# A change to a kernel

A Trainium2 kernel in raw Bass. Each change is traced through the code before it is run; then its result is given, and at the end why.

## The inputs

From the reference program:

~~~python
D_MODEL = 1024
BATCH = 1
SEQ = 256
DEPTH = 2
HEAD_DIM = 64
BLOCK_Q = 128
ROPE_THETA = 500000.0
ROPE_DIMS = HEAD_DIM // 4
EPS = 1e-6
SGU_GROUPS = 4
SGU_WIDTH = SGU_GROUPS * HEAD_DIM
SGU_CHUNK = 128
SB_HEADS = 4
SB_WIDTH = SB_HEADS * HEAD_DIM
NSA_HEADS = 4
NSA_WIDTH = NSA_HEADS * HEAD_DIM
NSA_KV = 6 * HEAD_DIM
CMP_LEN = 32
CMP_STRIDE = 16
CMP_HIDDEN = 256
SEL_LEN = 64
SEL_TOPN = 16
WINDOW = 512
FORCE_SCORE = 1e4
N_BRANCH = 3
IN_WIDTHS = (2 * SGU_WIDTH, SB_WIDTH, SB_WIDTH, SB_WIDTH, NSA_WIDTH, NSA_KV, 3 * NSA_HEADS, N_BRANCH * D_MODEL)
C_IN = sum(IN_WIDTHS)
IN_SPLITS = tuple(int(v) for v in np.cumsum(IN_WIDTHS)[:-1])
D_FF = 2752
N_EXPERTS = 8
TOP_K = 2
D_FF_EXPERT = 3584
MOE_TOKEN_BLOCK = 512
kernel_name = "hybrid_sgu_stickbreak_nsa_moe"
_drawn_inputs = setup_inputs
def setup_inputs(seed: int = 0) -> dict:
    key = jax.random.key(seed)
    ks = jax.random.split(key, 24)
    n_dense = (DEPTH + 1) // 2
    n_moe = DEPTH // 2
    nrm = lambda k, shape, sc: jax.random.normal(k, shape, jnp.float32) * sc
    return {
        "x": nrm(ks[0], (BATCH, SEQ, D_MODEL), 1.0),
        "norm1_g": 1.0 + nrm(ks[1], (DEPTH, D_MODEL), 0.02),
        "w_in": nrm(ks[2], (DEPTH, D_MODEL, C_IN), D_MODEL ** -0.5),
        "sgu_norm_g": 1.0 + nrm(ks[3], (DEPTH, SGU_WIDTH), 0.02),
        "sgu_w": nrm(ks[4], (DEPTH, SGU_GROUPS, SGU_CHUNK, SGU_CHUNK), SGU_CHUNK ** -0.5),
        "sgu_b": 1.0 + nrm(ks[5], (DEPTH, SGU_GROUPS, SGU_CHUNK), 0.1),
        "cmp_pos": nrm(ks[6], (DEPTH, 2, CMP_LEN, HEAD_DIM), 0.02),
        "cmp_w1": nrm(ks[7], (DEPTH, 2, CMP_LEN * HEAD_DIM, CMP_HIDDEN), (CMP_LEN * HEAD_DIM) ** -0.5),
        "cmp_w2": nrm(ks[8], (DEPTH, 2, CMP_HIDDEN, HEAD_DIM), CMP_HIDDEN ** -0.5),
        "w_branch": nrm(ks[9], (DEPTH, N_BRANCH, SB_WIDTH, D_MODEL), SB_WIDTH ** -0.5),
        "w_out": nrm(ks[10], (DEPTH, D_MODEL, D_MODEL), D_MODEL ** -0.5),
        "norm2_g": 1.0 + nrm(ks[11], (DEPTH, D_MODEL), 0.02),
        "ffn_w_gate": nrm(ks[12], (n_dense, D_MODEL, D_FF), D_MODEL ** -0.5),
        "ffn_w_up": nrm(ks[13], (n_dense, D_MODEL, D_FF), D_MODEL ** -0.5),
        "ffn_w_down": nrm(ks[14], (n_dense, D_FF, D_MODEL), D_FF ** -0.5),
        "router_w": nrm(ks[15], (n_moe, D_MODEL, N_EXPERTS), D_MODEL ** -0.5),
        "moe_w_gate": nrm(ks[16], (n_moe, N_EXPERTS, D_MODEL, D_FF_EXPERT), D_MODEL ** -0.5),
        "moe_w_up": nrm(ks[17], (n_moe, N_EXPERTS, D_MODEL, D_FF_EXPERT), D_MODEL ** -0.5),
        "moe_w_down": nrm(ks[18], (n_moe, N_EXPERTS, D_FF_EXPERT, D_MODEL), D_FF_EXPERT ** -0.5),
        "final_norm_g": 1.0 + nrm(ks[19], (D_MODEL,), 0.02),
    }
def setup_inputs(seed=0):
    import zlib
    import numpy as np
    out = dict(_drawn_inputs(seed))
    spreads = {}
    factors = {'sgu_norm_g': 3.771, 'cmp_pos': 3.598, 'final_norm_g': 2.834}
    for name, (base, spread) in spreads.items():
        noise = np.random.default_rng([zlib.crc32(name.encode()), seed]).standard_normal(out[name].shape)
        drawn = base * np.exp(spread * noise) if base else spread * noise
        out[name] = __import__('jax').numpy.asarray(drawn.astype(out[name].dtype))
    for name, factor in factors.items():
        out[name] = (out[name] * factor).astype(out[name].dtype)
    return out
~~~

## The kernel

This version passes the check below. Parts that the changes do not touch are left out, as marked.

~~~python
from contextlib import ExitStack
import concourse.bass as bass
from concourse import mybir
F32 = mybir.dt.float32
F32R = mybir.dt.float32r
I32 = mybir.dt.int32
U32 = mybir.dt.uint32
ALU = mybir.AluOpType
ACT = mybir.ActivationFunctionType
AX_X = mybir.AxisListType.X
P = 128
LAYERS = 2
D = 1024
T = 256
TT = T // P
# ... lines 16 to 27 left out
EXPERTS = 8
# ... lines 29 to 43 left out
MOE_UNITS = EXPERTS * PER_EXPERT
def bc(ap, axis, n):
    a = ap.unsqueeze(axis)
    shape = list(a.shape)
    shape[axis] = n
    return a.broadcast_to(shape)
def hybrid_trunk(nc, x, norm1_g, w_in, sgu_norm_g, sgu_w, sgu_b, cmp_pos, cmp_w1, cmp_w2, w_branch, w_out,
                 norm2_g, ffn_w_gate, ffn_w_up, ffn_w_down, router_w, moe_w_gate, moe_w_up, moe_w_down,
                 final_norm_g, rope, out):
    ctx = ExitStack()
    with ctx:
        def sb(name, shape, dt=F32):
            return ctx.enter_context(nc.sbuf_tensor(name, shape, dt))
        def sem(name):
            return ctx.enter_context(nc.semaphore(name))
# ... lines 59 to 66 left out
        ident = sb("ident", [P, P])
        ones = sb("ones", [P, P])
        later = sb("later", [P, P])
        before = sb("before", [P, P])
# ... lines 71 to 77 left out
        psum = ctx.enter_context(nc.psum_tensor("psum", [P, 8, 512], F32))
# ... lines 79 to 109 left out
        with ExitStack() as own:
            def mb(name, shape, dt=F32):
                return own.enter_context(nc.sbuf_tensor(name, shape, dt))
            pick = mb("pick", [P, EXPERTS + 1, TT, P])
            spread = mb("spread", [P, EXPERTS, T])
# ... lines 115 to 123 left out
            gated = mb("gated", [P, EXPERTS, TT, P])
            slot_no = mb("slot_no", [P, P])
            rw = mb("rw", [P, KC, EXPERTS])
            lg = mb("lg", [P, TT, EXPERTS])
            top_v = mb("top_v", [P, TT, 8])
            top_i = mb("top_i", [P, TT, 8], U32)
            top_f = mb("top_f", [P, TT, 2])
            ex = mb("ex", [P, TT, 2])
            hit = mb("hit", [P, 2, TT, EXPERTS])
            gate = mb("gate", [P, TT, EXPERTS])
            chosen = mb("chosen", [P, TT, EXPERTS])
            place = mb("place", [P, TT, EXPERTS])
            most = mb("most", [P, 1])
            most_i = mb("most_i", [P, 1], I32)
# ... lines 138 to 145 left out
        landed = [sem(f"landed{n}") for n in range(RAW)]
        hi_ready, lo_ready, unit_used = sem("hi_ready"), sem("lo_ready"), sem("unit_used")
        x_landed = [sem(f"x_landed{t}") for t in range(TT)]
        rope_landed, rw_landed = sem("rope_landed"), sem("rw_landed")
        posb_landed, w2_landed, sguw_landed, sgug_landed = sem("posb_landed"), sem("w2_landed"), sem("sguw_landed"), sem("sgug_landed")
        w1_landed = sem("w1_landed")
        gain_landed = sem("gain_landed")
        consts, pool_step, eps_ready = sem("consts"), sem("pool_step"), sem("eps_ready")
        sq_ready, rt_ready, hn_ready, hnT_done, xT_hi_ready, xT_ready = (
            sem("sq_ready"), sem("rt_ready"), sem("hn_ready"), sem("hnT_done"), sem("xT_hi_ready"), sem("xT_ready"))
        dve_step, act_sum, tile0_done = sem("dve_step"), sem("act_sum"), sem("tile0_done")
        sbT_ready, tokA_ready, tokB_ready, uv_ready = sem("sbT_ready"), sem("tokA_ready"), sem("tokB_ready"), sem("uv_ready")
        roped, dup_ready, kTp_done, kT_ready = sem("roped"), sem("dup_ready"), sem("kTp_done"), sem("kT_ready")
        qTp_done, qT_ready, sguTp_done, sguT_ready, sguT_cut = sem("qTp_done"), sem("qT_ready"), sem("sguTp_done"), sem("sguT_ready"), sem("sguT_cut")
        gate_copied, gates_ready = sem("gate_copied"), sem("gates_ready")
        z_done, zs_ready, soft_ready, lb_ready, sp_ready, sp_cut = sem("z_done"), sem("zs_ready"), sem("soft_ready"), sem("lb_ready"), sem("sp_ready"), sem("sp_cut")
        btw_done, arg_ready, aT_exp, aT_ready, yb_done, yb_hi = sem("btw_done"), sem("arg_ready"), sem("aT_exp"), sem("aT_ready"), sem("yb_done"), sem("yb_hi")
        small_T, small_T_ready = sem("small_T"), sem("small_T_ready")
        blk_ready, ck_done, hc_ready, hcT_done, hcT_ready, kc_done, kc_ready = (
            sem("blk_ready"), sem("ck_done"), sem("hc_ready"), sem("hcT_done"), sem("hcT_ready"), sem("kc_done"), sem("kc_ready"))
        vsq_ready, vrt_ready, vn_ready, mix_done, ya_ready, yaT_done, ya_hi = (
            sem("vsq_ready"), sem("vrt_ready"), sem("vn_ready"), sem("mix_done"), sem("ya_ready"), sem("yaT_done"), sem("ya_hi"))
        gsig = sem("gsig")
        s_done, sm_ready, p_exp, p_ready, pT_done, pT_ready, av_done, av_added, yc_ready, yc_hi, y_ready = (
            sem("s_done"), sem("sm_ready"), sem("p_exp"), sem("p_ready"), sem("pT_done"), sem("pT_ready"),
            sem("av_done"), sem("av_added"), sem("yc_ready"), sem("yc_hi"), sem("y_ready"))
        br_done, br_used, merged, mg_hi, mg_ready, h_mixed = (
            sem("br_done"), sem("br_used"), sem("merged"), sem("mg_hi"), sem("mg_ready"), sem("h_mixed"))
        f_silu_ready, f_hid_ready, f_hi_ready, f_lo_ready, h_ffn = (
# ... lines 175 to 180 stand in the diff
        e_silu_ready, e_hid_ready, e_T, eT_hi_ready, eT_ready = (
            sem("e_silu_ready"), sem("e_hid_ready"), sem("e_T"), sem("eT_hi_ready"), sem("eT_ready"))
        y_e_ready, scatter_done, h_added, rest_step = (
            sem("y_e_ready"), sem("scatter_done"), sem("h_added"), sem("rest_step"))
        out_ready, stored = sem("out_ready"), sem("stored")
        def load_unit(sp, u, src, i=0, every=0, parts=P):
            if u >= RAW:
                sp.wait_ge(lo_ready, i * every + (u - RAW + 1))
            n = 1
            for s in src.shape[1:]:
                n *= s
            dst = raw[0:parts, u % RAW, 0:n]
            if len(src.shape) == 3:
                dst = dst.rearrange("p (a b) -> p a b", a=src.shape[1])
            sp.dma_start(dst, src).then_inc(landed[u % RAW], 16)
# ... lines 196 to 227 left out
        def _(sp):
# ... lines 229 to 284 left out
            def expert_stream(start):
                expert_units(start - 2, 0, True)
                with sp.Fori(1, EXPERTS) as i:
                    expert_units(start - 2, i, False)
                for half in range(2):
                    r = 512 * (STEPS - 1) + 256 * half
                    load_unit(sp, start + MOE_UNITS - 2 + half,
                              moe_w_down[0, EXPERTS - 1, r:r + 256, :].rearrange("(k p) n -> p k n", p=P))
            expert_stream(MOE_U)
            sp.wait_ge(most_ready, 1)
            with sp.If(sp.value_load(most_i[0:1, 0:1], min_val=0, max_val=T) > CAPACITY):
# ... lines 296 to 301 left out
        def _(pool):
            steps = [0]
            def step(ins):
                steps[0] += 1
                ins.then_inc(pool_step, 1)
                pool.wait_ge(pool_step, steps[0])
            def load_gain(n, vector):
                if n:
                    pool.wait_ge(hn_ready, 4 * n)
                pool.dma_start(gain[:, :], vector.partition_broadcast(P)).then_inc(gain_landed, 16)
            load_gain(0, norm1_g[0])
            nc.gpsimd.memset(eps[:, :], EPS).then_inc(eps_ready, 1)
            nc.gpsimd.memset(ident[:, :], 0.0)
            nc.gpsimd.memset(ones[:, :], 1.0)
            nc.gpsimd.memset(later[:, :], 1.0)
            nc.gpsimd.memset(before[:, :], 1.0)
            nc.gpsimd.memset(cmp_mask[:, :, :], 0.0)
            step(nc.gpsimd.memset(causal[:, :, :], 0.0))
            nc.gpsimd.affine_select(out=ident[:, :], in_=ident[:, :], compare_op=ALU.not_equal, fill=1.0, base=0,
# ... lines 321 to 323 left out
            nc.gpsimd.affine_select(out=before[:, :], in_=before[:, :], compare_op=ALU.is_gt, fill=0.0, base=0,
# ... lines 325 to 332 left out
            for L in range(LAYERS):
# ... lines 334 to 344 left out
                for t in range(TT):
                    kv = tok[:, t, 512:896].rearrange("p (k c) -> p k c", k=6)
                    nc.gpsimd.tensor_copy(dup[:, t, 0:2, :].rearrange("p k (a c) -> p k a c", a=2), bc(kv[:, 0:2, :], 2, 2))
                    last = nc.gpsimd.tensor_copy(dup[:, t, 2:4, :].rearrange("p k (a c) -> p k a c", a=2), bc(kv[:, 2:5:2, :], 2, 2))
                last.then_inc(dup_ready, 1)
                for buffer, written, cut in ((att[:, :, :], sp_ready, sp_cut), (sc, aT_exp, aT_ready)):
                    pool.wait_ge(written, L + 1)
                    for diagonal in (buffer[:, :, 0:P], buffer[:, :, 2 * P:3 * P]):
                        last = nc.gpsimd.affine_select(out=diagonal, in_=diagonal, compare_op=ALU.is_gt, fill=0.0, base=0,
                                                       pattern=[[0, HEADS], [1, P]], channel_multiplier=-1)
                    last.then_inc(cut, 1)
                    if cut is sp_cut:
                        pool.wait_ge(sguT_ready, L + 1)
                        nc.gpsimd.affine_select(out=sgu_T[:, :, :], in_=sgu_T[:, :, :], compare_op=ALU.is_ge, fill=0.0, base=0,
                                                pattern=[[0, 4], [1, P]], channel_multiplier=-1).then_inc(sguT_cut, 1)
                pool.wait_ge(ck_done, 2 * L + 1)
                pool.dma_start(w1, cmp_w1[L, 1].rearrange("(c p) n -> p c n", p=P)).then_inc(w1_landed, 16)
                load_gain(2 * L + 1, norm2_g[L])
                if L == 0:
                    load_gain(2, norm1_g[1])
            load_gain(4, final_norm_g)
            pool.wait_ge(h_mixed, 4)
            pool.dma_start(rw[:, :, :], router_w[0].rearrange("(k p) e -> p k e", p=P)).then_inc(rw_landed, 16)
            nc.gpsimd.memset(pick[:, EXPERTS, :, :], 0.0)
            nc.gpsimd.iota(slot_no[:, :], pattern=[[1, P]], base=0, channel_multiplier=0,
                           allow_small_or_imprecise_dtypes=True).then_inc(consts, 1)
            def copies(half):
                pool.wait_ge(spread_ready, 4 * half + 4)
                if half:
                    pool.wait_ge(scatter_done, EXPERTS)
                nc.gpsimd.tensor_copy(spread_e[:, :], spread[:, 0, :]).then_inc(spread_e_ready, 1)
                with pool.Fori(1, EXPERTS) as i:
                    pool.wait_ge(scatter_done, i + EXPERTS * half)
                    nc.gpsimd.tensor_copy(spread_e[:, :], spread[:, i, :]).then_inc(spread_e_ready, 1)
            copies(0)
            pool.wait_ge(most_ready, 1)
            with pool.If(pool.value_load(most_i[0:1, 0:1], min_val=0, max_val=T) > CAPACITY):
                copies(1)
        @block.scalar
        def _(act):
            at = [0]
# ... lines 386 to 572 left out
            nc.scalar.activation(ex[:, :, 0], ex[:, :, 1], ACT.Exp).then_inc(ex_ready, 1)
            def expert_pass(half, start):
                e0, s0 = EXPERTS * half, EXPERTS * STEPS * half
# ... lines 576 to 607 left out
                with act.Fori(1, EXPERTS) as i:
                    expert(i, False)
                values(0, e0 + EXPERTS - 1, start + MOE_UNITS - 1)
            expert_pass(0, MOE_U)
            act.wait_ge(most_ready, 1)
            with act.If(act.value_load(most_i[0:1, 0:1], min_val=0, max_val=T) > CAPACITY):
# ... lines 614 to 618 left out
        def _(dve):
# ... lines 620 to 622 left out
            def step(ins):
                done[0] += 1
                ins.then_inc(dve_step, 1)
                dve.wait_ge(dve_step, done[0])
# ... lines 627 to 631 left out
            def norm(n, ready):
                dve.wait_ge(gain_landed, 16 * (n + 1))
                for t in range(TT):
                    dve.wait_ge(rt_ready, 2 * n + t + 1)
                    step(V.reciprocal(rstd[:, t:t + 1], rstd[:, t:t + 1]))
                    for a in range(0, D, 512):
                        V.scalar_tensor_tensor(out=hn[:, t, a:a + 512], in0=h[:, t, a:a + 512], scalar=rstd[:, t:t + 1],
                                               in1=gain[:, a:a + 512], op0=ALU.mult, op1=ALU.mult).then_inc(ready, 1)
# ... lines 640 to 648 left out
            def add_tile(t, psum_bank):
                return V.tensor_tensor(h[:, t, :].rearrange("p (b n) -> p b n", b=2), h[:, t, :].rearrange("p (b n) -> p b n", b=2),
                                       psum[:, psum_bank:psum_bank + 2, :], ALU.add)
            for L in range(LAYERS):
# ... lines 653 to 665 left out
                for k, (c0, stride, count) in enumerate(((256, HD, 4), (512, 2 * HD, 3))):
                    grp = tok[:, :, c0:c0 + stride * count].rearrange("p t (h c) -> p t h c", h=count)
                    x1, x2 = grp[:, :, :, 0:8], grp[:, :, :, 8:16]
                    cos, nsin, sin = (bc(rope_sb[:, :, a, :], 2, count) for a in range(3))
                    b1, b2 = tmp[:, 0, :, 0:count, :], tmp[:, 1, :, 0:count, :]
                    V.tensor_tensor(b1, x2, nsin, ALU.mult)
                    step(V.tensor_tensor(b2, x1, sin, ALU.mult))
                    V.tensor_tensor(x1, x1, cos, ALU.mult)
                    step(V.tensor_tensor(x2, x2, cos, ALU.mult))
                    V.tensor_tensor(x1, x1, b1, ALU.add)
                    last = V.tensor_tensor(x2, x2, b2, ALU.add)
                    if k:
                        last.then_inc(roped, 1)
                    else:
                        step(last)
                split_to(base + 8)
                dve.wait_ge(uv_ready, L + 1)
                for t in range(TT):
                    last = V.tensor_tensor_reduce(out=att[:, t, 0:256], in0=uv[:, t, 256:512], in1=uv[:, t, 256:512], scale=1.0, scalar=0.0,
                                                  op0=ALU.mult, op1=ALU.add, accum_out=small[:, t:t + 1])
                last.then_inc(vsq_ready, 1)
                dve.wait_ge(z_done, L + 1)
                V.tensor_scalar(sc, psum[:, 4:8, 0:384], SCALE, None, ALU.mult).then_inc(zs_ready, 1)
                split_to(base + 10)
                dve.wait_ge(soft_ready, 3 * L + 3)
                step(V.scalar_tensor_tensor(out=att[:, :, :], in0=sc, scalar=0.0, in1=att[:, :, :], op0=ALU.max, op1=ALU.add))
# ... lines 692 to 694 left out
                for half in range(2):
                    rows = slice(HD * half, HD * half + HD)
                    for c8 in range(2):
                        src = kT[rows, 0:2, :].rearrange("p v (m l) -> p v l m", l=16)[:, :, half:16:2, c8:c8 + CMP_M]
                        pos = posT[rows, 32 * L:32 * L + 32].rearrange("p (v c) -> p v c", v=2)[:, :, 8 * c8:8 * c8 + 8]
                        last = V.tensor_tensor(blk[rows, :, 8 * c8:8 * c8 + 8, :], src, bc(pos, 3, CMP_M), ALU.add)
                last.then_inc(blk_ready, 1)
                dve.wait_ge(vrt_ready, L + 1)
                step(V.reciprocal(small[:, 4:6], small[:, 2:4]))
                dve.wait_ge(sgug_landed, 16 * (L + 1))
                for t in range(TT):
                    last = V.scalar_tensor_tensor(out=uv[:, t, 256:512], in0=uv[:, t, 256:512], scalar=small[:, 4 + t:5 + t],
                                                  in1=sgu_g[:, :], op0=ALU.mult, op1=ALU.mult)
# ... lines 708 to 714 left out
                for t in range(TT):
                    last = V.tensor_tensor(uv[:, t, 256:512].rearrange("p (g d) -> p g d", g=4), mix[:, t, :, :],
                                           bc(biasT[:, L, :], 2, HD), ALU.add)
                step(last)
                V.tensor_tensor(uv[:, :, 0:256], uv[:, :, 0:256], uv[:, :, 256:512], ALU.mult).then_inc(ya_ready, 1)
# ... lines 720 to 724 left out
                def scores(n):
                    dve.wait_ge(s_done, 3 * L + n + 1)
                    step(V.tensor_tensor(sc, psum[:, 4:8, 0:384], bc(causal[:, :, :].rearrange("p b k -> p (b k)"), 1, HEADS), ALU.add))
                    V.tensor_reduce(small[:, 40:44], sc[:, :, 0:P], AX_X, ALU.max)
                    step(V.tensor_reduce(small[:, 44:48], sc[:, :, P:3 * P], AX_X, ALU.max))
                    V.tensor_scalar(small[:, 48:56], small[:, 40:48], -SCALE, None, ALU.mult).then_inc(sm_ready, 1)
                def weights(n, branch):
                    dve.wait_ge(p_exp, 3 * L + n + 1)
                    dve.wait_ge(gsig, L + 1)
                    step(V.reciprocal(small[:, 128:136], small[:, 56:64]))
                    g = small[:, 16:40].rearrange("p (t h b) -> p t h b", t=TT, b=3)[:, :, :, branch]
                    step(V.tensor_tensor(small[:, 136:144].rearrange("p (t h) -> p t h", t=TT), small[:, 128:136].rearrange("p (t h) -> p t h", t=TT), g, ALU.mult))
                    V.tensor_tensor(sc[:, :, 0:P], sc[:, :, 0:P], bc(small[:, 136:140], 2, P), ALU.mult)
                    V.tensor_tensor(sc[:, :, P:3 * P], sc[:, :, P:3 * P], bc(small[:, 140:144], 2, 2 * P), ALU.mult).then_inc(p_ready, 1)
# ... lines 739 to 753 left out
                V.tensor_tensor(ysum.rearrange("p a t -> p (a t)"), ysum.rearrange("p a t -> p (a t)"), psum[:, 2, :], ALU.add).then_inc(av_added, 1)
                dve.wait_ge(s_done, 3 * L + 3)
                pcf = pc[:, :, :, :, :].rearrange("p a t j m -> p (a t j) m")
                for half in range(2):
                    last = V.tensor_tensor(pc[:, half, :, :, :], psum[:, half, 0:64].rearrange("p (t j m) -> p t j m", t=TT, j=2)[:, :, :, 0:CMP_M],
                                           bc(cmp_mask[:, :, :], 2, 2), ALU.add)
                step(last)
                step(V.tensor_reduce(small[:, 144:152], pcf, AX_X, ALU.max))
                step(V.tensor_scalar(small[:, 152:160], small[:, 144:152], NEG / 10, None, ALU.max))
                V.tensor_tensor(pcf, pcf, bc(small[:, 152:160], 2, CMP_M), ALU.subtract).then_inc(sm_ready, 1)
                dve.wait_ge(p_exp, 3 * L + 3)
                step(V.tensor_reduce(small[:, 160:168], pcf, AX_X, ALU.add))
                step(V.tensor_scalar(small[:, 168:176], small[:, 160:168], 1e-30, None, ALU.max))
                step(V.reciprocal(small[:, 176:184], small[:, 168:176]))
                for half in range(2):
                    g = small[:, 16:40].rearrange("p (t j a b) -> p t j a b", t=TT, j=2, b=3)[:, :, :, half, 0]
                    last = V.tensor_tensor(small[:, 184 + 4 * half:188 + 4 * half].rearrange("p (t j) -> p t j", t=TT),
                                           small[:, 176 + 4 * half:180 + 4 * half].rearrange("p (t j) -> p t j", t=TT), g, ALU.mult)
                step(last)
                V.tensor_tensor(pcf, pcf, bc(small[:, 184:192], 2, CMP_M), ALU.mult).then_inc(p_ready, 1)
                def merge(n, b):
# ... lines 775 to 780 left out
                    V.tensor_tensor(g, g, psum[:, 4 + b, :], ALU.mult).then_inc(br_used, 1)
                    dve.wait_ge(br_used, 12 * L + 4 * n + b + 1)
                    if n:
                        last = V.tensor_tensor(m, m, g, ALU.add)
                        if n == 2:
                            last.then_inc(merged, 1)
                        else:
                            step(last)
# ... lines 789 to 802 left out
                V.tensor_tensor(ysum.rearrange("p a t -> p (a t)"), ysum.rearrange("p a t -> p (a t)"), psum[:, 2, :], ALU.add).then_inc(yc_ready, 1)
# ... lines 804 to 823 left out
                if L == 0:
                    transposed_lo(1, 4)
                    def group(g, i, par, w=512):
# ... lines 827 to 830 left out
                        V.tensor_tensor(f_hid[:, 0:w], f_silu[:, 0:w], psum[:, 5 + 2 * par, 0:w], ALU.mult).then_inc(f_hid_ready, 1)
# ... lines 832 to 845 left out
                            split_lo(dve, u + 2, i, 6)
                    at[0] = FFN_U + 28
                    for g in (9, 10):
                        split_to(FFN_U + 3 * g + 1)
                        group(g, 0, g % 2)
                        split_to(FFN_U + 3 * g + 2)
                        low(g, 0, g % 2)
                        split_to(FFN_U + 3 * g + 3)
                    split_to(MIX1_U)
                    dve.wait_ge(tile0_done, 2)
                    add_tile(0, 0).then_inc(h_ffn, 1)
                    dve.wait_ge(unit_used, MIX1_U)
                    add_tile(1, 2).then_inc(h_ffn, 1)
                    dve.wait_ge(h_ffn, 2)
            split_to(MOE_U + 2)
# ... lines 861 to 900 stand in the diff
                                    sel_hi[:, :, :].rearrange("p (b k) s -> p b (k s)", b=2).bitcast(F32), ALU.subtract).then_inc(sel_ready, 1)
                def add(i, c):
                    dve.wait_ge(scatter_done, i + (c + 1))
                    for t in range(TT):
                        for n in range(2):
                            bank = (5, 6, 7, 2)[2 * t + n]
                            hh = h[:, t, 512 * n:512 * n + 512]
                            last = V.tensor_tensor(hh, hh, psum[:, bank, :], ALU.add)
                    last.then_inc(h_added, 1)
                def expert(i, first):
                    base = start - 2
                    for j in range(STEPS):
                        n = s0 + j
                        for u in range(base + 6 * j + 2, base + 6 * j + 6):
                            if not first or u >= at[0]:
# ... lines 916 to 920 left out
                        V.tensor_tensor(e_hid[:, :], e_silu[:, :], psum[:, 1, :], ALU.mult).then_inc(e_hid_ready, 1)
# ... lines 922 to 924 left out
                        if j == 1 and not first:
                            add(i, e0 - 1)
# ... lines 927 to 932 left out
                with dve.Fori(1, EXPERTS) as i:
                    expert(i, False)
                add(0, e0 + EXPERTS - 1)
                dve.wait_ge(h_added, EXPERTS * (half + 1))
            expert_pass(0, MOE_U, step)
            with dve.If(dve.value_load(most_i[0:1, 0:1], min_val=0, max_val=T) > CAPACITY):
                rest = [0]
                def rest_of(ins):
                    rest[0] += 1
                    ins.then_inc(rest_step, 1)
                    dve.wait_ge(rest_step, rest[0])
                expert_pass(1, MOE_U + MOE_UNITS, rest_of)
            for t in range(TT):
                V.tensor_tensor_reduce(out=hn[:, t, :], in0=h[:, t, :], in1=h[:, t, :], scale=1.0, scalar=0.0,
                                       op0=ALU.mult, op1=ALU.add, accum_out=ssq[:, t:t + 1]).then_inc(sq_ready, 1)
            dve.wait_ge(sq_ready, 2)
            norm(4, out_ready)
# ... lines 950 to 955 stand in the diff
                    pe.wait_ge(hn_ready, 4 * n + b + 1)
                    for a in range(4):
                        last = M.transpose(psum[:, bank + b, a * P:(a + 1) * P], hn[:, t, (k + a) * P:(k + a + 1) * P], ident[:, :])
                    last.then_inc(hnT_done, 1)
            def rows(L, u, chunks, bank, n=UNIT, used=True):
                w = unit(pe, u, KC, n=n)
                for c in range(chunks):
                    width = min(P, n // KC - c * P)
                    for k in range(KC):
                        last = mm3(psum[0:width, bank, c * T:(c + 1) * T], [a[:, k, c * P:c * P + width] for a in w],
                                   [a[:, k, :] for a in xT], k == 0, k == KC - 1)
                return last
            def tokens(u, width, bank):
                for half in range(2):
                    w = unit(pe, u + half, 4, n=4 * width)
                    for t in range(TT):
                        for k in range(4):
                            kk = 4 * half + k
                            last = mm3(psum[:, bank + t, 0:width], [a[:, kk, t * P:(t + 1) * P] for a in xT],
                                       [a[:, k, :] for a in w], kk == 0, kk == KC - 1)
                    last.then_inc(unit_used, 1)
# ... lines 977 to 982 stand in the diff
                    rows(L, base + n, 2, 4 + n).then_inc(unit_used, 1)
                if L == 0:
                    pe.wait_ge(posb_landed, 32)
                    M.transpose(psum[:, 3, 0:64], pos_b, ident[0:64, 0:64])
                    M.transpose(psum[:, 3, 64:72], sb_b, ident[0:8, 0:8]).then_inc(small_T, 1)
                for n, (width, bank) in enumerate(((512, 6), (CKV_N, 0), (512, 2))):
                    if L == 0 and n == 2:
                        pe.wait_ge(small_T_ready, 1)
                    tokens(base + 2 + 2 * n, width, bank)
                def gate_unit(n):
                    if n >= 2:
                        pe.wait_ge(gate_copied, 12 * L + n - 1)
                    else:
                        pe.wait_ge(tokB_ready, L + 1)
                    rows(L, base + 8 + n, 2, n % 2).then_inc(unit_used, 1)
                pe.wait_ge(sbT_ready, L + 1)
                pe.wait_ge(tokA_ready, L + 1)
                for hh in range(HEADS):
                    r, j = slice(HD * (hh % 2), HD * (hh % 2) + HD), hh // 2
                    M.matmul(psum[:, 4 + hh, 0:T], sbT[r, 2 + j, 0:P], sbT[r, j, :], start=True, stop=True)
                    last = M.matmul(psum[:, 4 + hh, T:T + P], sbT[r, 2 + j, P:T], sbT[r, j, P:T], start=True, stop=True)
# ... lines 1004 to 1008 left out
                for k in range(4):
                    for t in range(TT):
                        c = (k % 2) * T + t * P
                        last = M.transpose(psum[:, 2 + k // 2, c:c + P], dup[:, t, k, :], ident[:, :])
# ... lines 1013 to 1015 left out
                for hh in range(HEADS):
                    M.matmul(psum[:, 4 + hh, 0:T], later[:, :], att[:, hh, 0:T], start=True, stop=False)
                    M.matmul(psum[:, 4 + hh, P:T], ones[:, :], att[:, hh, T:T + P], start=False, stop=True)
                    last = M.matmul(psum[:, 4 + hh, T:T + P], later[:, :], att[:, hh, T:T + P], start=True, stop=True)
                last.then_inc(btw_done, 1)
                pe.wait_ge(kT_ready, L + 1)
                for a in range(2):
                    for t in range(TT):
                        last = M.transpose(psum[:, 2, a * T + t * P:a * T + (t + 1) * P], tok[:, t, 256 + a * P:256 + (a + 1) * P], ident[:, :])
                last.then_inc(qTp_done, 1)
                pe.wait_ge(sguw_landed, 16 * (L + 1))
                for g in range(4):
                    last = M.transpose(psum[:, 3, g * P:(g + 1) * P], sgu_raw[:, g, :], ident[:, :])
                last.then_inc(sguTp_done, 1)
                gate_unit(3)
                def hidden(v):
                    for c in range(CMP_C):
                        last = M.matmul(psum[0:CMP_M, 2 + v, 0:256], blk[:, v, c, :], w1[:, c, :], start=c == 0, stop=c == CMP_C - 1)
                    last.then_inc(ck_done, 1)
                def hidden_T(v):
                    pe.wait_ge(hc_ready, 2 * L + v + 1)
                    for a in range(2):
                        last = M.transpose(psum[:, 2 + v, 16 * a:16 * a + CMP_M], hid_c[:, v, a * P:(a + 1) * P], ident[0:CMP_M, 0:CMP_M])
# ... lines 1039 to 1045 left out
                for g in range(4):
                    o = psum[:, 3, :].rearrange("p (t c) -> p t c", t=TT)[:, :, g * HD:(g + 1) * HD]
                    last = M.matmul(o, sgu_T[:, g, :], uv[:, :, 256 + g * HD:256 + (g + 1) * HD], start=True, stop=True)
# ... lines 1049 to 1051 left out
                for hh in range(HEADS):
                    r, j = slice(HD * (hh % 2), HD * (hh % 2) + HD), hh // 2
                    M.matmul(psum[r, 4, j * T:(j + 1) * T], tok[:, 0, hh * HD:(hh + 1) * HD], sc[:, hh, 0:T], start=True, stop=False)
                    last = M.matmul(psum[r, 4, j * T + P:(j + 1) * T], tok[:, 1, hh * HD:(hh + 1) * HD], sc[:, hh, T:T + P], start=False, stop=True)
                last.then_inc(yb_done, 1)
                def scores(n):
# ... lines 1058 to 1061 left out
                    for hh in range(HEADS):
                        r, j = slice(HD * (hh % 2), HD * (hh % 2) + HD), hh // 2
                        M.matmul(psum[:, 4 + hh, 0:P], qT[r, j, 0:P], kT[r, 2 + n, 0:P], start=True, stop=True)
                        last = M.matmul(psum[:, 4 + hh, P:3 * P], qT[r, j, P:T], kT[r, 2 + n, :], start=True, stop=True)
                    last.then_inc(s_done, 1)
                def weights_T(n):
                    pe.wait_ge(p_ready, 3 * L + n + 1)
                    for hh in range(HEADS):
                        for b in range(3):
                            last = M.transpose(psum[:, 4 + hh, b * P:(b + 1) * P], sc[:, hh, b * P:(b + 1) * P], ident[:, :])
                    last.then_inc(pT_done, 1)
                def outputs(n, c0):
# ... lines 1074 to 1078 left out
                    for hh in range(HEADS):
                        r, j = slice(HD * (hh % 2), HD * (hh % 2) + HD), hh // 2
                        M.matmul(psum[r, 2, j * T:(j + 1) * T], tok[:, 0, c0:c0 + HD], att[:, hh, 0:T], start=True, stop=False)
                        last = M.matmul(psum[r, 2, j * T + P:(j + 1) * T], tok[:, 1, c0:c0 + HD], att[:, hh, T:T + P], start=False, stop=True)
# ... lines 1083 to 1092 left out
                for a in range(2):
                    last = M.matmul(psum[:, 2, 64:64 + CMP_M], w2k[:, a, :], hid_cT[:, 0, a, :], start=a == 0, stop=a == 1)
# ... lines 1095 to 1097 left out
                for a in range(2):
                    last = M.matmul(psum[0:CMP_M, 3, 64:64 + HD], hid_cT[:, 1, a, :], w2v[:, a, :], start=a == 0, stop=a == 1)
                last.then_inc(kc_done, 1)
                pe.wait_ge(kc_ready, 2 * L + 1)
                for a in range(2):
                    for t in range(TT):
                        last = M.transpose(psum[:, 2, a * T + t * P:a * T + (t + 1) * P], uv[:, t, a * P:(a + 1) * P], ident[:, :])
# ... lines 1105 to 1116 left out
                for half in range(2):
                    r = slice(HD * half, HD * half + HD)
                    for t in range(TT):
                        for j in range(2):
                            c = 16 * (2 * t + j)
                            last = M.matmul(psum[:, half, c:c + CMP_M], qT[r, j, t * P:(t + 1) * P], kcT[r, :], start=True, stop=True)
                last.then_inc(s_done, 1)
                def outputs_c():
                    pe.wait_ge(pT_ready, 3 * L + 3)
                    pe.wait_ge(av_added, 2 * L + 2)
                    for hh in range(HEADS):
                        r, j = slice(HD * (hh % 2), HD * (hh % 2) + HD), hh // 2
                        last = M.matmul(psum[r, 2, j * T:(j + 1) * T], vc[:, :], att[0:CMP_M, hh, 0:T], start=True, stop=True)
# ... lines 1130 to 1145 left out
                for half in range(2):
                    for t in range(TT):
                        for j in range(2):
                            hh = 2 * j + half
                            c = (hh % 2) * T + t * P
                            last = M.transpose(psum[0:CMP_M, hh // 2, c:c + P], pc[:, half, t, j, :], ident[:, :])
                last.then_inc(pT_done, 1)
                branch(1)
                pe.wait_ge(y_ready, 3 * L + 3)
                branch(2)
                for n in range(4):
                    pe.wait_ge(mg_ready, 4 * L + n + 1)
                    w = unit(pe, base + 23 + n, 2)
                    for t in range(TT):
                        for k in range(2):
                            kk = 2 * n + k
                            for b in range(2):
                                last = mm3(psum[:, 2 * t + b, :], [a[:, kk, t * P:(t + 1) * P] for a in xT],
                                           [a[:, k, b * 512:(b + 1) * 512] for a in w], kk == 0, kk == KC - 1)
# ... lines 1165 to 1170 stand in the diff
                    def gate_up(g, i, par, u, every, n=UNIT):
                        if not (isinstance(i, int) and g < 2):
                            pe.wait_ge(f_hid_ready, i * 2 + (g - 1))
                        for k2, bank in enumerate((4 + 2 * par, 5 + 2 * par)):
                            w = unit(pe, u + k2, KC, i, every, n=n)
                            for c in range(2):
                                width = min(P, n // KC - c * P)
                                for k in range(KC):
                                    last = mm3(psum[0:width, bank, c * T:(c + 1) * T], [a[:, k, c * P:c * P + width] for a in w],
                                               [a[:, k, :] for a in xT], k == 0, k == KC - 1)
                            last.then_inc(unit_used, 1)
                    def down(g, i, par, u, every, first=False):
                        pe.wait_ge(f_lo_ready, i * 2 + (g + 1))
                        w = unit(pe, u, 2, i, every)
                        for c in range(2):
# ... lines 1186 to 1202 left out
                    down(9, 0, 1, FFN_U + 31, 6)
                    pe.wait_ge(f_lo_ready, 11)
                    for c, parts in enumerate((P, FT - P)):
                        w = unit(pe, FFN_U + 32 + c, 1, parts=parts, n=D)
                        for t in range(TT):
                            for b in range(2):
                                last = mm3(psum[:, 2 * t + b, :], [f[0:parts, 0, c, t * P:(t + 1) * P] for f in (f_hi, f_lo)],
                                           [a[:, 0, b * 512:(b + 1) * 512] for a in w], False, c == 1)
                            if c and t == 0:
                                last.then_inc(tile0_done, 1)
                        last.then_inc(unit_used, 1)
            pe.wait_ge(xTf_ready, 4)
            pe.wait_ge(rw_landed, 16)
            for t in range(TT):
                for k in range(KC):
# ... lines 1218 to 1228 stand in the diff
                    for k in range(KC):
                        for c in range(TT):
                            last = M.matmul(psum[:, 5 + k // 4, (k % 4) * P:(k % 4 + 1) * P], hn[:, c, k * P:(k + 1) * P],
                                            pick[:, e, c, :], start=c == 0, stop=c == TT - 1)
                    last.then_inc(gather_done, 1)
                def scatter(i, c):
                    pe.wait_ge(y_e_ready, i + (c + 1))
                    pe.wait_ge(spread_e_ready, i + (c + 1))
                    for t in range(TT):
                        for n in range(2):
                            last = M.matmul(psum[:, (5, 6, 7, 2)[2 * t + n], :], spread_e[:, t * P:(t + 1) * P],
                                            y_e[:, 512 * n:512 * n + 512], start=True, stop=True)
                    last.then_inc(scatter_done, 1)
                def down(i, j, u, n):
                    pe.wait_ge(eT_ready, i * STEPS + (n + 1))
# ... lines 1244 to 1251 left out
                def expert(i, first):
                    base = start - 2
                    for j in range(STEPS):
# ... lines 1255 to 1265 left out
                                for k in range(4):
                                    kk = 4 * hf + k
                                    last = mm3(psum[:, k2, :], [a[:, kk, :] for a in (sel_hi, sel_lo)],
                                               [a[:, k, :] for a in w], kk == 0, kk == KC - 1)
                                last.then_inc(unit_used, 1)
                        if j == 0 and not first:
                            down(i, STEPS - 1, base + 4, s0 - 1)
                        if j == 1 and not first:
                            scatter(i, e0 - 1)
                        if j == STEPS - 1:
                            gather(i + 1)
                        if j:
                            down(i, j - 1, base + 6 * j + 4, n - 1)
                        if j == 1 and not first:
                            pe.wait_ge(h_added, i + e0)
                        pe.wait_ge(e_hid_ready, i * STEPS + (n + 1))
# ... lines 1282 to 1290 stand in the diff
                    if e % 2:
                        last.then_inc(spreadT_done, 1)
                expert(0, True)
                with pe.Fori(1, EXPERTS) as i:
                    expert(i, False)
                down(0, STEPS - 1, start + MOE_UNITS - 2, s0 + EXPERTS * STEPS - 1)
                scatter(0, e0 + EXPERTS - 1)
            expert_pass(0, MOE_U)
            pe.wait_ge(most_ready, 1)
            with pe.If(pe.value_load(most_i[0:1, 0:1], min_val=0, max_val=T) > CAPACITY):
                expert_pass(1, MOE_U + MOE_UNITS)
_INS = ["x", "norm1_g", "w_in", "sgu_norm_g", "sgu_w", "sgu_b", "cmp_pos", "cmp_w1", "cmp_w2", "w_branch", "w_out",
        "norm2_g", "ffn_w_gate", "ffn_w_up", "ffn_w_down", "router_w", "moe_w_gate", "moe_w_up", "moe_w_down",
        "final_norm_g"]
def kernel(**inputs):
# ... lines 1306 to 1321 left out
~~~

## The check

Each version is built for the chip and then run in the instruction-level simulator with its race detector on. The run must end, and the outputs must be finite and agree with the reference within bounds. A version can fail by a data race, a semaphore race, a deadlock, NaN or inf, wrong values, a read of memory that it has not written, or a refusal by the build. The simulator fills memory that was never written with NaN and refuses most reads of bytes that still belong to an earlier tile.

## Change 1, to the kernel above

~~~diff
--- before.py
+++ after.py
@@ -175,6 +175,7 @@
             sem("f_silu_ready"), sem("f_hid_ready"), sem("f_hi_ready"), sem("f_lo_ready"), sem("h_ffn"))
         xTf_ready, lg_done, dv_ready, ex_ready, chosen_ready, pos_done, most_ready = (
             sem("xTf_ready"), sem("lg_done"), sem("dv_ready"), sem("ex_ready"), sem("chosen_ready"), sem("pos_done"), sem("most_ready"))
+        counts_done = sem("counts_done")
         pick_ready, gated_ready, spreadT_done, spread_ready, spread_e_ready = (
             sem("pick_ready"), sem("gated_ready"), sem("spreadT_done"), sem("spread_ready"), sem("spread_e_ready"))
         gather_done, sel_hi_ready, sel_ready = sem("gather_done"), sem("sel_hi_ready"), sem("sel_ready")
@@ -861,40 +862,47 @@
             dve.wait_ge(lg_done, 1)
             dve.wait_ge(consts, 2)
             step(V.tensor_copy(lg[:, :, :], psum[:, 0, 0:16].rearrange("p (t e) -> p t e", t=TT)))
-            for t in range(TT):
-                step(V.max(top_v[:, t, :], lg[:, t, :]))
-                step(V.max_index(top_i[:, t, :], top_v[:, t, :], lg[:, t, :]))
-            V.tensor_copy(top_f[:, :, :], top_i[:, :, 0:2])
+            for op in (lambda t: V.max(top_v[:, t, :], lg[:, t, :]),
+                       lambda t: V.max_index(top_i[:, t, :], top_v[:, t, :], lg[:, t, :])):
+                op(0)
+                step(op(1))
             V.tensor_tensor(ex[:, :, 1], top_v[:, :, 1], top_v[:, :, 0], ALU.subtract).then_inc(dv_ready, 1)
+            step(V.tensor_copy(top_f[:, :, :], top_i[:, :, 0:2]))
+            for n in range(2):
+                last = V.tensor_tensor(hit[:, n, :, :], bc(slot_no[:, 0:EXPERTS], 1, TT), bc(top_f[:, :, n], 2, EXPERTS), ALU.is_equal)
+            step(last)
+            V.tensor_tensor(chosen[:, :, :], hit[:, 0, :, :], hit[:, 1, :, :], ALU.add).then_inc(chosen_ready, 1)
             dve.wait_ge(ex_ready, 1)
             step(V.tensor_scalar(ex[:, :, 1], ex[:, :, 0], 1.0, None, ALU.add))
             step(V.reciprocal(ex[:, :, 1], ex[:, :, 1]))
-            step(V.tensor_tensor(ex[:, :, 0], ex[:, :, 0], ex[:, :, 1], ALU.mult))
-            for n in range(2):
-                step(V.tensor_tensor(hit[:, n, :, :], bc(slot_no[:, 0:EXPERTS], 1, TT), bc(top_f[:, :, n], 2, EXPERTS), ALU.is_equal))
-            V.tensor_tensor(chosen[:, :, :], hit[:, 0, :, :], hit[:, 1, :, :], ALU.add).then_inc(chosen_ready, 1)
-            dve.wait_ge(chosen_ready, 1)
-            for n in range(2):
-                step(V.tensor_tensor(hit[:, n, :, :], hit[:, n, :, :], bc(ex[:, :, 1 - n], 2, EXPERTS), ALU.mult))
-            step(V.tensor_tensor(gate[:, :, :], hit[:, 0, :, :], hit[:, 1, :, :], ALU.add))
             dve.wait_ge(pos_done, 1)
             step(V.scalar_tensor_tensor(out=place[:, :, :], in0=psum[:, 1, 0:16].rearrange("p (t e) -> p t e", t=TT), scalar=1.0,
                                         in1=chosen[:, :, :], op0=ALU.add, op1=ALU.mult))
-            step(V.tensor_scalar(place[:, :, :], place[:, :, :], -1.0, None, ALU.add))
-            step(V.tensor_reduce(most[:, :], psum[:, 1, 16:24], AX_X, ALU.max))
-            V.tensor_copy(most_i[:, :], most[:, :]).then_inc(most_ready, 1)
             def expert_pass(half, start, step):
                 e0, s0 = EXPERTS * half, EXPERTS * STEPS * half
                 if half:
                     dve.wait_ge(h_added, EXPERTS)
                     step(V.tensor_scalar(place[:, :, :], place[:, :, :], float(-CAPACITY), None, ALU.add))
+                V.scalar_tensor_tensor(out=pick[:, 0, :, :], in0=bc(place[:, :, 0], 2, P), scalar=-1.0, in1=bc(slot_no[:, :], 1, TT),
+                                       op0=ALU.add, op1=ALU.is_equal).then_inc(pick_ready, 1)
                 for c in range(TT):
-                    last = V.tensor_tensor(pick[:, 0:EXPERTS, c, :], bc(slot_no[:, :], 1, EXPERTS), bc(place[:, c, :], 2, P), ALU.is_equal)
+                    last = V.scalar_tensor_tensor(out=pick[:, 1:EXPERTS, c, :], in0=bc(place[:, c, 1:EXPERTS], 2, P), scalar=-1.0,
+                                                  in1=bc(slot_no[:, :], 1, EXPERTS - 1), op0=ALU.add, op1=ALU.is_equal)
                 last.then_inc(pick_ready, 1)
-                dve.wait_ge(pick_ready, half + 1)
+                if not half:
+                    step(V.tensor_tensor(ex[:, :, 0], ex[:, :, 0], ex[:, :, 1], ALU.mult))
+                    for n in range(2):
+                        last = V.tensor_tensor(hit[:, n, :, :], hit[:, n, :, :], bc(ex[:, :, 1 - n], 2, EXPERTS), ALU.mult)
+                    step(last)
+                    step(V.tensor_tensor(gate[:, :, :], hit[:, 0, :, :], hit[:, 1, :, :], ALU.add))
+                dve.wait_ge(pick_ready, 2 * half + 2)
                 for c in range(TT):
                     last = V.tensor_tensor(gated[:, :, c, :], pick[:, 0:EXPERTS, c, :], bc(gate[:, c, :], 2, P), ALU.mult)
                 last.then_inc(gated_ready, 1)
+                if not half:
+                    dve.wait_ge(counts_done, 1)
+                    step(V.tensor_reduce(most[:, :], psum[:, 1, 16:24], AX_X, ALU.max))
+                    V.tensor_copy(most_i[:, :], most[:, :]).then_inc(most_ready, 1)
                 def gathered(i, c):
                     dve.wait_ge(sel_hi_ready, i + (c + 1))
                     V.tensor_tensor(sel_lo[:, :, :].rearrange("p (b k) s -> p b (k s)", b=2), psum[:, 5:7, :],
@@ -950,6 +958,9 @@
         @block.tensor
         def _(pe):
             M = nc.tensor
+            def keep_clock(count):
+                for _ in range(count):
+                    M.matmul(psum[:, 7, 384:512], ident[:, :], ident[:, :], start=True, stop=True)
             def transpose_hn(n, bank):
                 for b in range(4):
                     t, k = b // 2, 4 * (b % 2)
@@ -977,6 +988,7 @@
             pe.wait_ge(consts, 1)
             for L in range(LAYERS):
                 base = MIX1_U * L
+                keep_clock(12 if L else 9)
                 transpose_hn(2 * L, 0)
                 pe.wait_ge(xT_ready, 8 * L + 4)
                 for n in range(2):
@@ -1165,6 +1177,7 @@
                         if n == 3 and t == 0:
                             last.then_inc(tile0_done, 1)
                     last.then_inc(unit_used, 1)
+                keep_clock(12)
                 transpose_hn(2 * L + 1, 4)
                 if L == 0:
                     pe.wait_ge(xT_ready, 8)
@@ -1218,11 +1231,10 @@
                     last = M.matmul(psum[:, 0, t * 8:t * 8 + 8], xTf[:, k, t * P:(t + 1) * P], rw[:, k, :], start=k == 0, stop=k == KC - 1)
             last.then_inc(lg_done, 1)
             pe.wait_ge(chosen_ready, 1)
-            M.matmul(psum[:, 1, 0:8], before[:, :], chosen[:, 0, :], start=True, stop=True)
-            M.matmul(psum[:, 1, 8:16], before[:, :], chosen[:, 1, :], start=True, stop=False)
-            M.matmul(psum[:, 1, 8:16], ones[:, :], chosen[:, 0, :], start=False, stop=True)
+            M.matmul(psum[:, 1, 0:16], before[:, :], chosen[:, :, :].rearrange("p t e -> p (t e)"), start=True, stop=False)
+            M.matmul(psum[:, 1, 8:16], ones[:, :], chosen[:, 0, :], start=False, stop=True).then_inc(pos_done, 1)
             M.matmul(psum[:, 1, 16:24], ones[:, :], chosen[:, 0, :], start=True, stop=False)
-            M.matmul(psum[:, 1, 16:24], ones[:, :], chosen[:, 1, :], start=False, stop=True).then_inc(pos_done, 1)
+            M.matmul(psum[:, 1, 16:24], ones[:, :], chosen[:, 1, :], start=False, stop=True).then_inc(counts_done, 1)
             def expert_pass(half, start):
                 e0, s0 = EXPERTS * half, EXPERTS * STEPS * half
                 def gather(e):
@@ -1282,9 +1294,10 @@
                         for f in range(4):
                             last = M.transpose(psum[:, 2, f * P:(f + 1) * P], e_hid[:, f * P:(f + 1) * P], ident[:, :])
                         last.then_inc(e_T, 1)
-                pe.wait_ge(pick_ready, half + 1)
+                pe.wait_ge(pick_ready, 2 * half + 1)
                 gather(0)
                 pe.wait_ge(gated_ready, half + 1)
+                pe.wait_ge(most_ready, 1)
                 for e in range(EXPERTS):
                     for c in range(TT):
                         last = M.transpose(psum[:, 1 + e // 2, (e % 2) * T + c * P:(e % 2) * T + (c + 1) * P], gated[:, e, c, :], ident[:, :])
~~~

### Trace

1. Hunks in order.
 - A new semaphore `counts_done`.
 - DVE routing: `max`/`max_index` are paired over t. `chosen` moves before `ex_ready`, and the wait on `chosen_ready` goes. The -1 on `place` is folded into the `pick` writes. `pick_ready` counts two per pass. The gate arithmetic and `most` move into `expert_pass`.
 - PE: `keep_clock` writes `psum[:, 7, 384:512]` at three places.
 - PE routing matmuls on bank 1: columns 0:16 are merged. `pos_done` moves to the second matmul, and `counts_done` goes on the fourth.
 - PE expert pass: the pick wait becomes `2 * half + 1`, and a `most_ready` wait is added before the gated transposes.

2. Paired top-2. `op(0); step(op(1))` for `V.max` writes `top_v[:, 0]` and `top_v[:, 1]`, and the DVE waits on the second one's increment. Can `max_index(0)` read a stale `top_v[:, 0]`? The Trainium skill gives VectorE a strict FIFO, with each operation draining the pipe before the next starts, and asks for a semaphore or one intervening operation for a same-engine read-after-write. The t=0 write has both behind it. The same holds for `top_i` before the `top_f` copy, and both `top_v` slices are settled before the subtraction.

3. `ex`. DVE writes `ex[:, :, 1]` with `dv_ready`; ACT then writes `ex[:, :, 0]` from it with `ex_ready`. DVE next overwrites `ex[:, :, 1]` only after `dve.wait_ge(ex_ready, 1)`. The +1, the reciprocal and, later, the product each carry a `step`. ACT's wait on `dv_ready` is in left-out lines that the diff does not change. This chain is ordered.

4. `hit`, `chosen` and the removed wait. `hit` for n=0,1 reads `top_f` after its step; `chosen` reads `hit` after `step(last)`. The removed `dve.wait_ge(chosen_ready, 1)` had covered two things: later in-place writes of `hit`, and reads of `chosen`. PE executes `pe.wait_ge(chosen_ready, 1)` before the matmul chain whose end gives `pos_done`, and DVE waits `pos_done` before `place`. So `chosen` is complete before DVE reads it, and its read of `hit` is over before `hit` is multiplied. That gap is covered transitively.

5. Merged matmul values. The first matmul gives `before`·chosen for 16 columns (t,e flattened; `chosen` is contiguous [P, 2, 8]). The second adds `ones`·chosen[:,0] on 8:16 with `start=False`, so those bits are set and it accumulates. Columns 0:8 get no matmul with `stop=True` here; the attention code has the same form (0:T with `stop=False`, then P:T with `stop=True`), and the skill says `last_mm` has no observable effect on hardware. The third, with `start=True`, clears bits of the bank but not its data, and nothing accumulates onto 0:16 afterwards. The values are right.

6. Order of `place` against the counts. PE queue: matmul to 0:16; matmul to 8:16 with `.then_inc(pos_done, 1)`; matmul to 16:24; matmul to 16:24 with `.then_inc(counts_done, 1)`. All are in bank 1 on 128 output partitions, that is, all four quadrants. DVE: `dve.wait_ge(pos_done, 1)`, then `scalar_tensor_tensor` with `in0=psum[:, 1, 0:16]`. Does anything hold PE's third and fourth matmuls until DVE's read ends, or DVE until they end? PE has no wait between the second and the third. DVE's first wait on `counts_done` comes after `gated`, well past the read. Before the change, `pos_done` sat on the last matmul and closed this.
 The bytes differ (0:16 against 16:24), but the Trainium skill on PSUM says guarding goes by bank × quadrant, not by address: a TensorE write and a VectorE read of one bank and quadrant collide even at disjoint columns. PE continues straight into the third matmul as `pos_done` releases DVE, so the two accesses are unordered and close in time. This one follows through to a PSUM bank conflict.

7. `most`. `dve.wait_ge(counts_done, 1)` precedes the reduction of `psum[:, 1, 16:24]`. PE's next writer of bank 1 is the gated transpose with e=0 (`1 + e // 2` = 1), now behind `pe.wait_ge(most_ready, 1)`. `most_ready` follows the copy that follows the stepped reduction. `gather(0)` meanwhile writes banks 5 and 6. This later read is guarded on both sides.

8. `pick` arithmetic. `place` holds (pos+1)·chosen; adding -1 and comparing with `slot_no` gives pos, or -1 for unchosen, as before. In half 1, `-CAPACITY` is added first with a step, again equivalent. Shapes: out [P, 2, 128] for expert 0, and [P, 7, 128] per c for the rest, with matching broadcasts. All are SBUF operands.

9. `pick_ready` counts. Half 0: expert 0 gives 1, the remainder 2; PE waits 1 and reads `pick[:, 0]`; DVE waits 2. Half 1: 3 and 4, against PE's 3 and DVE's 4. `gather(1)` comes after PE's `gated_ready` wait, which implies count 2. The increments come from DVE alone, so counts are unambiguous. Half 1 overwrites `pick` after `h_added` reaches 8, which follows the last scatter and thus the earlier gathers.

10. Deadlock. DVE needs `counts_done`, which PE gives before any wait on `pick_ready`. PE needs `pick_ready` 1, `gated_ready` 1 and `most_ready` 1, in DVE's order of production; none of these needs later PE work. In half 1 `most_ready` already stands at 1. No cycle appears.

11. `keep_clock`. `ident` is ready by `pe.wait_ge(consts, 1)`. At L=0 the bank is untouched. Mid-layer, bank 7 was last read by merge with b=3 (`4 + b`), and PE has already waited `mg_ready` 4L+4 for the mixed result; the split itself is in left-out lines. At L=1's start, the last FFN use of bank 7 is g=9 (par 1), consumed before `f_lo_ready` reached 11. `transpose_hn` and `tokens` later overwrite bank 7 on the same engine. No conflict is seen among the printed lines.

12. Weighing. The routing values, counts and wait cycles hold. The fault is step 6: DVE's read of bank 1 columns 0:16 is unordered with PE's count matmuls into the same bank, met in the first and only routing phase. A detector working on bytes alone would miss it, since the columns are disjoint; that is the remaining chance of a pass. The forecast is a PSUM bank conflict reported as a data race.

Verdict before the run: it fails with a data race (chance of passing: 24 in 100).

### Result

The version failed with a data race.

~~~text
PsumBankConflict: PSUM bank conflict (core 0): DVE READ(psum) and the earlier PE WRITE(psum) both use PSUM bank 1, partitions 0-31, and nothing orders them: the earlier instruction is PE instruction #3899 and engine DVE is only synchronized with PE instructions through #3897.
Prior Instruction I-8043 :  PE Matmult out=[dt.float32@psum_set+528:[[4096, 128], [1, 8]]] in=[dt.float32@chosen_set+8:[[16, 128], [1, 8]], dt.float32@ones_set:[[128, 128], [1, 128]]] start_tensor_calc=False stop_tensor_calc=True tile_size=(128, 128) tile_position=(0, 0)  update:S[counts_done]++1
Current Instruction I-3378 : DVE TensorScalarPtr wait:S[pos_done]>=1 out=[dt.float32@place_set:[[16, 128], [1, 16]]] in=[dt.float32@psum_set+512:[[4096, 128], [1, 16]], 1, dt.float32@chosen_set:[[16, 128], [1, 16]]] op0=AluOpType.add reverse0=False op1=AluOpType.mult reverse1=False apply_transpose=False is_tensor_scalar_addr=False is_scalar_tensor_tensor=True is_tensor_tensor_scan=False negate_second_output=False  update:S[dve_step]++1
~~~

## Trying a fix

Step 6 found this fault. The message's PE Matmult at `psum_set+528` is a count matmul of `ones` with `chosen[:, 0, :]`; the DVE read at `psum_set+512` is the `place` read, which holds only `pos_done`, ordering PE through #3897, not #3899.

~~~diff
--- before.py
+++ after.py
@@ -902,5 +902,5 @@
                 if not half:
                     dve.wait_ge(counts_done, 1)
-                    step(V.tensor_reduce(most[:, :], psum[:, 1, 16:24], AX_X, ALU.max))
+                    step(V.tensor_reduce(most[:, :], psum[:, 0, 16:24], AX_X, ALU.max))
                     V.tensor_copy(most_i[:, :], most[:, :]).then_inc(most_ready, 1)
                 def gathered(i, c):
@@ -1234,6 +1234,6 @@
             M.matmul(psum[:, 1, 0:16], before[:, :], chosen[:, :, :].rearrange("p t e -> p (t e)"), start=True, stop=False)
             M.matmul(psum[:, 1, 8:16], ones[:, :], chosen[:, 0, :], start=False, stop=True).then_inc(pos_done, 1)
-            M.matmul(psum[:, 1, 16:24], ones[:, :], chosen[:, 0, :], start=True, stop=False)
-            M.matmul(psum[:, 1, 16:24], ones[:, :], chosen[:, 1, :], start=False, stop=True).then_inc(counts_done, 1)
+            M.matmul(psum[:, 0, 16:24], ones[:, :], chosen[:, 0, :], start=True, stop=False)
+            M.matmul(psum[:, 0, 16:24], ones[:, :], chosen[:, 1, :], start=False, stop=True).then_inc(counts_done, 1)
             def expert_pass(half, start):
                 e0, s0 = EXPERTS * half, EXPERTS * STEPS * half
~~~

The counts now use bank 0, whose `lg` read ends before `chosen_ready`, so bank 1 gets no write until `most_ready`. The reduction holds `counts_done`, and `gather(0)` uses banks 5 and 6; the next writers of bank 0 come after `most_ready`. No count or allocation changes. The risk left is a left-out user of bank 0, or a second fault in the `pick_ready` split or `keep_clock` that the first one hid. Both look unlikely. Chance of passing: 88 in 100.

The patched version passed the check.

The run confirms that bank 0 clears the conflict; the patched version was not run on a chip. The message's write reads `chosen_set+8` and updates `counts_done`: it is the matmul with `chosen[:, 1, :]`, not `chosen[:, 0, :]`. The patch cures the fault and keeps the early `pos_done`, with no wait added. Moving `pos_done` to the last matmul would also do, but would give that up. The printed lines alone do not show every user of bank 0; for those in left-out lines only the passing run speaks.

## Why change 1 failed

The deciding rule comes from the Trainium skill's PSUM page: engines are kept apart by bank and 32-partition quadrant, not by address. Before the change the `place` read stood after a `pos_done` on the last matmul, which protected it.

A chip would be exposed too: the page says an overlap raises `PSUM_COLLISION` and mostly corrupts the read. Whether the two overlap in time on a chip is not run.

The trace in hindsight. The forecast was right. Step 6 decided it, and the message names the last of the two writes that follow `pos_done`.

Step 1 is false in a count: "writes `psum[:, 7, 384:512]` at three places". The diff has two calls, `keep_clock(12 if L else 9)` and `keep_clock(12)`, besides the definition; over two layers they run four times.

Step 11 rested in part on left-out lines (the merge split and the FFN loop). Step 3 leaned on ACT's unseen wait on `dv_ready`. The result settles step 12's doubt about a byte-only detector: the check goes by bank. The patched version keeps `keep_clock` and the reordered routing, and the check accepted both.

To carry over. When a completion increment is moved to an earlier matmul of a run, check which banks the remaining matmuls write: a VectorE or ScalarE access released by it must not share a bank and quadrant with them, even at disjoint columns, unless another wait orders the two.
